# A change to a kernel

A Trainium2 kernel in Tile. Each change is traced through the code before it is run; then its result is given, and at the end why.

## The inputs

From the reference program:

~~~python
D_MODEL = 1024
BATCH = 1
SEQ = 128
DEPTH = 1
DEC_BATCH = 1
DEC_SEQ = 1024
PAST_LEN = 128
GRID_W = 64
D_RNN = 1024
N_LRU_HEADS = 4
LRU_HEAD_DIM = D_RNN // N_LRU_HEADS
LRU_C = 8.0
CONV_W = 4
CONV_LEFT = 2
CONV_RIGHT = 1
D_FNET = 512
N_FNET_GROUPS = 8
FNET_GROUP_DIM = D_FNET // N_FNET_GROUPS
N_IN = 2 * D_RNN + D_FNET + 2 * D_MODEL
D_FF = ((8 * D_MODEL + 3 * 256 - 1) // (3 * 256)) * 256
EPS = 1e-6
kernel_name = "hybrid_rglru_fnet_diffusion_step"
_drawn_inputs = setup_inputs
def setup_inputs(seed: int = 0) -> dict:
    key = jax.random.key(seed)
    ks = jax.random.split(key, 26)
    f32 = jnp.float32
    nrm = lambda k, s, sc: jax.random.normal(k, s, f32) * sc
    u = jax.random.uniform(ks[15], (DEPTH, 2, D_RNN), f32, minval=0.9, maxval=0.999)
    a0 = u ** (1.0 / LRU_C)
    lru_lambda = jnp.log(a0) - jnp.log1p(-a0)
    return {
        "x_prompt": nrm(ks[0], (BATCH, SEQ, D_MODEL), 1.0),
        "x_sample": nrm(ks[1], (DEC_BATCH, DEC_SEQ, D_MODEL), 1.0),
        "state_lru": nrm(ks[2], (DEC_BATCH, DEPTH, 2, D_RNN), 0.5),
        "c": nrm(ks[3], (DEC_BATCH, D_MODEL), 1.0),
        "c_ctx": nrm(ks[4], (D_MODEL,), 1.0),
        "norm1_g": 1.0 + nrm(ks[5], (DEPTH, D_MODEL), 0.02),
        "norm2_g": 1.0 + nrm(ks[6], (DEPTH, D_MODEL), 0.02),
        "ada_w": nrm(ks[7], (DEPTH, D_MODEL, 6 * D_MODEL), 0.02),
        "ada_b": nrm(ks[8], (DEPTH, 6 * D_MODEL), 0.02),
        "w_in": nrm(ks[9], (DEPTH, D_MODEL, N_IN), D_MODEL ** -0.5),
        "b_in": nrm(ks[10], (DEPTH, N_IN), 0.02),
        "conv_w": nrm(ks[11], (DEPTH, CONV_W, D_RNN), CONV_W ** -0.5),
        "conv_b": nrm(ks[12], (DEPTH, D_RNN), 0.02),
        "lru_wa": nrm(ks[13], (DEPTH, 2, N_LRU_HEADS, LRU_HEAD_DIM, LRU_HEAD_DIM), LRU_HEAD_DIM ** -0.5),
        "lru_ba": nrm(ks[14], (DEPTH, 2, D_RNN), 0.02),
        "lru_wx": nrm(ks[16], (DEPTH, 2, N_LRU_HEADS, LRU_HEAD_DIM, LRU_HEAD_DIM), LRU_HEAD_DIM ** -0.5),
        "lru_bx": nrm(ks[17], (DEPTH, 2, D_RNN), 0.02),
        "lru_lambda": lru_lambda,
        "w_lru_out": nrm(ks[18], (DEPTH, D_RNN, D_MODEL), D_RNN ** -0.5),
        "w_fnet_out": nrm(ks[19], (DEPTH, D_FNET, D_MODEL), D_FNET ** -0.5),
        "w_out": nrm(ks[20], (DEPTH, D_MODEL, D_MODEL), D_MODEL ** -0.5),
        "ffn_w_in": nrm(ks[21], (DEPTH, D_MODEL, 2 * D_FF), D_MODEL ** -0.5),
        "ffn_w_out": nrm(ks[22], (DEPTH, D_FF, D_MODEL), D_FF ** -0.5),
        "final_g": 1.0 + nrm(ks[23], (D_MODEL,), 0.02),
    }
def setup_inputs(seed=0):
    import zlib
    import numpy as np
    out = dict(_drawn_inputs(seed))
    spreads = {}
    factors = {'norm1_g': 4.608, 'norm2_g': 7.801, 'lru_ba': 8.0, 'lru_bx': 7.469, 'final_g': 2.907}
    for name, (base, spread) in spreads.items():
        noise = np.random.default_rng([zlib.crc32(name.encode()), seed]).standard_normal(out[name].shape)
        drawn = base * np.exp(spread * noise) if base else spread * noise
        out[name] = __import__('jax').numpy.asarray(drawn.astype(out[name].dtype))
    for name, factor in factors.items():
        out[name] = (out[name] * factor).astype(out[name].dtype)
    return out
~~~

## The kernel

This version passes the check below. Parts that the changes do not touch are left out, as marked.

~~~python
import math
import sys
from contextlib import ExitStack
import numpy as np
import concourse.bass as bass
import concourse.tile as tile
from concourse import mybir
from concourse._compat import with_exitstack
F32 = mybir.dt.float32
F32R = mybir.dt.float32r
AF = mybir.ActivationFunctionType
ALU = mybir.AluOpType
PSUM = bass.MemoryType.PSUM
DRAM = bass.MemoryType.DRAM
P = 128
D = 1024
KD = D // P
LAT = 1024
CTX = 128
T = LAT + CTX
CH = T // 3
H = T // 2
# ... lines 23 to 30 stand in the diff
EPS = 1e-6
NT = 33
MARGIN = 2.0
_VECS = [("n1g", 8), ("n2g", 8), ("fg", 8), ("b_in", 36), ("cw", 32), ("cb", 8), ("ba", 16), ("bx", 16),
         ("lam", 16), ("st", 16), ("ada_b", 48), ("c", 16)]
VOFF, NV = {}, 0
# ... lines 37 to 39 left out
def v3(ap):
    return ap.rearrange("p (c n) -> p c n", c=3)
class Step:
    def __init__(self, t, pe, post=None, pieces=(), pre=None, before=None, quiet=False):
        self.t, self.pe, self.post, self.pieces, self.pre, self.before = t, pe, post, list(pieces), pre, before
        self.quiet, self.after = quiet, None
# ... lines 46 to 52 stand in the diff
    lp = ctx.enter_context(tc.tile_pool(name="lp", bufs=4))
    tp = ctx.enter_context(tc.tile_pool(name="tp", bufs=NT))
    sm = ctx.enter_context(tc.tile_pool(name="sm", bufs=2))
    psa = ctx.enter_context(tc.tile_pool(name="psa", bufs=2, space=PSUM))
    dr = ctx.enter_context(tc.tile_pool(name="dr", bufs=1, space=DRAM))
    pools, open_pools = {}, {}
    def open_pool(key, *defs, **kw):
        for g in reversed(open_pools.pop(key, [])):
            g.__exit__(None, None, None)
        gs = [tc.tile_pool(name=n, bufs=b, reuse_waits="tile", **kw) for n, b in defs]
        for (n, _), g in zip(defs, gs):
            pools[n.rstrip("0123456789")] = g.__enter__()
        open_pools[key] = gs
    def close_pools():
        for key in list(open_pools):
            open_pool(key)
    scope = {"w": 0}
    def scope_w(n):
        scope["w"] = n
        open_pool("w", *([("wraw%d" % n, 4), ("who%d" % n, 5)] if n == 1 else [("wraw%d" % n, 3), ("whl%d" % n, 3)]))
# ... lines 73 to 75 left out
    held = []
# ... lines 77 to 79 left out
    def TT(name, dt=F32, shape=(P, T)):
        t = tp.tile(list(shape), dt, name=name, tag="T")
        held.append(t)
        return t
    def LL(name, shape=(P, T)):
        return lp.tile(list(shape), F32, name=name, tag="L")
    def Z(name="z"):
        return pools["psz"].tile([P, 3, 512], F32, name=name, tag="z")
    def G(name="g"):
        return pools["psg"].tile([P, 2, 512], F32, name=name, tag="g")
    def A(name="a"):
        return psa.tile([P, 512], F32, name=name, tag="a")
# ... lines 92 to 94 left out
    sgb_d = dr.tile([KD, P, T], F32, name="sgb_d")
    gbob_d = dr.tile([KD, P, T], F32, name="gbob_d")
# ... lines 97 to 116 left out
    def V(name, i=0, n=1):
# ... lines 118 to 140 left out
    pieces, scopes = [], []
    state = {"dma": 0, "prep": 0}
    raws, hls = {}, {}
    class Item:
        def __init__(self, dma, prep, scope):
            self.dma, self.prep, self.scope = dma, prep, scope
    def raw_tile():
        return pools["wraw"].tile([P, 1024], F32, name="wr", tag="wr")
    def piece_dma(i):
        src = pieces[i]
# ... lines 151 to 156 left out
    cost = {"A": 0.0, "D": 0.0}
    def piece_prep(i):
        if isinstance(pieces[i], Item):
            hls[i] = pieces[i].prep()
            return
        r = raws.pop(i)
        h = pools["whl"].tile([P, 2, 1024], F32R, name="hl", tag="hl")
        nc_a.copy(h[:, 0], r)
        nc_v.tensor_sub(h[:, 1], r, h[:, 0].bitcast(F32))
        hls[i] = h
        cost["A"] += 1.1
        cost["D"] += 1.25
    def advance(dma_to, prep_to):
        end = next((i for i in range(state["prep"], len(pieces)) if scopes[i] != scope["w"]), len(pieces))
        prep_to = min(prep_to, end)
        dma_to = min(dma_to, end)
        while state["prep"] < prep_to:
            if state["dma"] <= state["prep"]:
                piece_dma(state["dma"])
                state["dma"] += 1
            piece_prep(state["prep"])
            state["prep"] += 1
# ... lines 179 to 186 stand in the diff
            for i, (w, xx) in enumerate(passes):
                for c in range(3):
                    nc_t.matmul(ps[:, c, :CH], w, xx[:, c * CH:(c + 1) * CH],
                                start=(k == first and i == 0), stop=(k == last and i == 2))
    def split(src, hi, lo, eng=None):
        (eng or nc_v.tensor_copy)(hi, src)
        nc_v.tensor_sub(lo, src, hi.bitcast(F32))
    def token_tiles(lo, hi):
        out = []
        for a in range(lo, hi, P):
            n = min(P, hi - a)
            out.append((a + n - P, P - n, a, n))
        return out
    def stat_mean(acc, *spans):
        st = A("st")
        for t, (a, _, _, _) in enumerate(q for s in spans for q in token_tiles(*s)):
            nc_t.matmul(st[:, 2 * t:2 * t + 2], acc[:, a:a + P], omean[:], start=True, stop=True)
# ... lines 204 to 212 left out
    def stat_bcast(rr, dst, skip=None):
# ... lines 214 to 226 left out
        nc_v.tensor_tensor(na, nl, lam, op=ALU.min)
# ... lines 228 to 230 left out
        nc_v.tensor_scalar(e2, ey, 2.0, None, op0=ALU.add)
# ... lines 232 to 244 left out
        nc_v.tensor_scalar(pm, nl, 0.0, None, op0=ALU.max)
        nc_v.scalar_tensor_tensor(spp, ser, 2.0, pm, op0=ALU.mult, op1=ALU.add)
        nc_v.tensor_scalar(spn, spp, -8.0, None, op0=ALU.mult)
        nc_v.tensor_scalar(spp, spp, 8.0, None, op0=ALU.mult)
    hhi, hlo = [None] * KD, [None] * KD
    def ada_split(q):
        hl = []
# ... lines 252 to 261 left out
        ps = A("adaps")
# ... lines 263 to 304 left out
    bg = []
    def drain(n=0):
        while len(bg) > n:
            bg.pop(0)[0]()
    def zpost_sigmoid_spill(dst, bi):
        def post(ps, m):
            s = TT("sg")
            nc_a.activation(v3(s[:]), ps[:, :, :CH], AF.Sigmoid, bias=V("b_in", bi + m))
            nc_p.dma_start(dst[m], s[:])
            cost["A"] += 1.3
        return post
    def zstep(piece, post, m, hi=None, lo=None, free=False):
        box = {}
        def pe(hl):
            ps = Z()
            box["ps"] = ps
            mm3(ps, hl[0], lambda k: k, range(KD), hi or hhi, lo or hlo, 0, KD - 1)
            if free:
                (hi or hhi).clear()
                (lo or hlo).clear()
# ... lines 325 to 366 left out
    def xr_post(ps, b):
# ... lines 368 to 370 left out
        bias = V("b_in", b)
# ... lines 372 to 375 left out
        cw = [V("cw", 8 * k + b) for k in range(4)]
# ... lines 377 to 389 left out
    def gate_steps(b):
        box = {}
        steps = []
        hd = b // 2
        for g in range(4):
            def pe(hl, g=g):
                ps = Z()
                box["ps"] = ps
                if g == 0:
                    box["hl"] = hl[0]
                mm3(ps, box["hl"], lambda k, g=g: 2 * g + k - 2 * hd, (2 * hd, 2 * hd + 1), xchi, xclo,
                    2 * hd, 2 * hd + 1)
            def post(g=g):
                t = TT(f"g{b}_{g}")
                d = g // 2
                nc_a.activation(v3(t[:]), box["ps"][:, :, :CH], AF.Sigmoid,
                                bias=V("ba" if g % 2 == 0 else "bx", 8 * d + b))
                box["g", g] = t
                cost["A"] += 1.3
                if g == 3:
                    bg.extend(lru_tasks(b, box))
                    if b % 2 == 1:
                        for q in (b - 1, b):
                            del xchi[q], xclo[q]
            steps.append(Step(2.95, pe, post, [gatew[b // 2, b % 2]] if g == 0 else [], quiet=g < 3))
        return steps
    def lru_tasks(b, box):
# ... lines 417 to 437 left out
        def f_scan(d):
# ... lines 439 to 444 left out
            else:
# ... lines 446 to 449 left out
                nc_v.tensor_tensor_scan(rv(sq[d], LAT, T), rv(a[d], LAT, T), rv(r[d], LAT, T), 0.0,
                                        op0=ALU.mult, op1=ALU.add)
                nc_v.tensor_copy(stt[:, 8 + b:9 + b], sq[d][:, LAT:LAT + 1])
        def f_rec():
            nc_v.tensor_add(sq[0], sq[0], sq[1])
        def f_p():
            nc_v.tensor_mul(sq[0], sq[0], e["gel"])
            nc_p.dma_start(p_d[b], sq[0][:])
            del xc[b]
            for q in (a, sq, r, gi):
                q.clear()
            box.clear()
            e.clear()
        seq = [(f_load, 0, 0)]
        for f, ca, cd in ((f_exp, 1.35, 0), (f_tanh, 1.35, 0), (f_ix, 0, 1.35), (f_sq, 0, 0.7), (f_m2, 0, 1.35),
                          (f_sqrt, 1.3, 0), (f_scan, 0, 3.1)):
            for d in range(2):
                seq.append(((lambda f=f, d=d: f(d)), ca, cd))
        seq.append((f_rec, 0, 1.35))
        seq.append((f_p, 0, 1.35))
        return seq
# ... lines 471 to 489 stand in the diff
                    rh = hl_k[:, 0, (k % 4) * 256:(k % 4) * 256 + 256]
                    rl = hl_k[:, 1, (k % 4) * 256:(k % 4) * 256 + 256]
                    th, tl = hhi[k][:, t * P:(t + 1) * P], hlo[k][:, t * P:(t + 1) * P]
                    nc_t.matmul(ps, th, rh, start=(k == 0), stop=False)
                    nc_t.matmul(ps, th, rl, start=False, stop=False)
                    nc_t.matmul(ps, tl, rh, start=False, stop=(k == KD - 1))
# ... lines 496 to 502 stand in the diff
                nc_v.tensor_add(xs[t // 4][:, t % 4:t % 4 + n, :], z, bias.to_broadcast([P, n, 256]))
            cost["D"] += 3.5
# ... lines 505 to 633 stand in the diff
            t = LL("pl")
            nc_s.dma_start(t[:], p_d[k])
            lbox["p", k] = t
        def g(k):
            if k + 1 < KD:
# ... lines 639 to 646 stand in the diff
        q = lbox.pop(("gbob", m))
        nc_v.tensor_mul(v3(s[:]), ps[:, :, :CH], v3(s[:]))
        nc_v.tensor_add(s, s, q)
        for h in range(2):
            sc = s[:, h * H:(h + 1) * H]
            t = mx[h][m] = TT("mx", F32R, (P, 2, H))
            nc_a.copy(t[:, 0], sc)
            nc_v.tensor_sub(t[:, 1], sc, t[:, 0].bitcast(F32))
        cost["D"] += 4.2
        cost["A"] += 1.4
    x2 = [None] * KD
    acc2 = {}
    def resid(dst, ps, gq, m, src, lo, hi):
        e = min(hi, LAT)
        nc_v.scalar_tensor_tensor(dst[:, lo:e], ps[:, :e - lo], mods[:, gq, 0, m:m + 1], src[:, lo:e],
                                  op0=ALU.mult, op1=ALU.add)
        if e < hi:
            nc_v.scalar_tensor_tensor(dst[:, e:hi], ps[:, e - lo:hi - lo], mods[:, gq, 1, m:m + 1], src[:, e:hi],
                                      op0=ALU.mult, op1=ALU.add)
# ... lines 666 to 669 left out
    def accum_sq(m, lo, hi, add, new=None):
# ... lines 671 to 679 left out
    def mm_half(ps, w, ks, xs, first=True, last=True):
# ... lines 681 to 688 left out
    def wo_step(m, half):
        box = {}
# ... lines 691 to 704 left out
        def post():
            src = lbox.pop(("x", m, half))
# ... lines 707 to 721 left out
        def pre():
# ... lines 723 to 732 left out
    def norm2_bcast(half):
# ... lines 734 to 739 left out
        dst, skip = [], []
# ... lines 741 to 754 left out
        def f(k):
            norm2_scale(k, 0)
            t = bop[k] = TT("b1", F32R, (P, 2, H))
            o = x2[k][:, :H]
            nc_a.activation(t[:, 0], o, AF.Identity, bias=mods[:, 1, 0, k:k + 1])
            nc_v.scalar_tensor_tensor(t[:, 1], o, mods[:, 1, 0, k:k + 1], t[:, 0].bitcast(F32), op0=ALU.add,
                                      op1=ALU.subtract)
            norm2_shift(k, 0)
        return [((lambda k=k: f(k)), 1.6, 1.6) for k in (1, 5, 2, 6, 3, 7, 0, 4)]
    def norm2_tasks1():
        def f(q):
            for k in (q, q + 4):
                norm2_scale(k, 1)
                norm2_shift(k, 1)
            b12, b2 = x2[q][:, H:], x2[q + 4][:, H:]
            t = b22[q] = TT("b22", F32R, (P, 2, H))
            nc_a.copy(t[:, 0], b2)
            nc_v.tensor_sub(x2[q][:, :H], b12, x2[q][:, :H])
            nc_v.tensor_sub(b12, b2, b12)
            nc_v.tensor_sub(t[:, 1], b2, t[:, 0].bitcast(F32))
        def g(q):
            b2 = x2[q + 4][:, H:]
            nc_v.tensor_sub(b2, b2, x2[q][:, :H])
            nc_v.tensor_sub(x2[q + 4][:, :H], x2[q + 4][:, :H], b2)
            for k in (q, q + 4):
                thi[k] = TT("thi", F32R, (P, 2, H))
                tlo[k] = TT("tlo", F32R, (P, 2, H))
                split(two(x2[k][:]), thi[k], tlo[k][:], nc_a.copy)
                x2[k] = None
# ... lines 784 to 788 left out
        def f(k):
            if name == "B11":
                return bop[k][:, 0], bop[k][:, 1]
            if name == "B21":
                return bop[k + 4][:, 0], bop[k + 4][:, 1]
            if name == "B22":
                return b22[k][:, 0], b22[k][:, 1]
            q, c = {"T1": (k, 0), "T3": (k, 1), "T4": (k + 4, 0), "T2": (k + 4, 1)}[name]
            return thi[q][:, c], tlo[q][:, c]
# ... lines 798 to 803 left out
    def unit_items(j, rest):
# ... lines 805 to 812 left out
        def parts(src):
# ... lines 814 to 843 left out
        tail = [Item(no, lambda: parts(un.x[:, 512:]), 1), Item(no, lambda: parts(un.x[:, 0:512]), 1),
                Item(no, lambda: parts(un.a2[:, 512:]), 1), Item(no, s4_, 1)]
        return s2 + tail if rest else head + s2 + a12 + tail
    def unit_steps(j, rest=None, W=None):
# ... lines 848 to 851 left out
            def pe(hl):
                if first:
                    setattr(un, grp, G())
                w = hl[0]
                mm_half(getattr(un, grp), lambda e, k: w[:, e, k * P:(k + 1) * P], range(4), x_of(x), first)
# ... lines 857 to 868 left out
            nc_v.tensor_add(two(un.w1[:, 0:H]), ps("be"), two(un.w1[:, 0:H]))
# ... lines 870 to 897 left out
        for n, item in zip(order, items):
            grp, x, first, post = todo[n]
# ... lines 900 to 913 left out
    def fo_step(gi, m):
# ... lines 915 to 917 left out
        box = {}
        def pe(hl):
            ps = Z()
            box["ps"] = ps
            if m % per == 0:
                fbox["w"] = hl[0]
            mm3(ps, fbox["w"], lambda j: (m % per) * n + j - js[0], js, shi, slo, js[0], js[-1])
        def post():
            resid2(x2[m], box["ps"], 3, m, x2[m])
            resid(x2[m], box["ps"][:, 2, :], 3, m, x2[m], 768, T)
            cost["D"] += 1.6
            nxt = GRPS[gi + 1]
            if m % 2 == 0 and m // 2 < len(nxt):
                s_load(nxt[m // 2])
            if m % 2 == 1 and m // 2 < len(nxt):
                s_split(nxt[m // 2])
            if m == KD - 1:
                for j in js:
                    del shi[j], slo[j]
        def pre():
# ... lines 938 to 940 left out
        return Step(1.47 * n, pe, post, [w_ff[gi - 1, m // 2] if n == 4 else w_ff2[m // 4]] if m % per == 0 else [],
                    pre=pre)
    SPANS = ((640, T), (0, CH), (CH, 640))
    def last_step(si, ms):
        lo, hi = SPANS[si]
        js = GRPS[-1]
        box = {}
# ... lines 948 to 969 left out
        def post():
            for b, m in enumerate(ms):
                resid(x2[m], box["ps"][:, b, :], 3, m, x2[m], lo, hi)
            for m in ms:
                accum_sq(m, lo, hi, nc_v.tensor_add if (si == 2 and m > 5) or (si == 1 and m > 5) else nc_p.tensor_add, TT)
        return Step(0.0, pe, post, [w_ff[len(GRPS) - 2, q] for q in range(3)] if si == 0 and ms[0] == 0 else [])
    def final_bcast(si):
        lo, hi = SPANS[si]
        a = A("bc")
        nb["bc"] = a
        stat_bcast(nb["rr"], [a[:, t * P:(t + 1) * P] for t in range((hi - lo) // P)])
    def final_out(si, groups=((0,), (1,), (2,), (3,), (4,), (5,), (6,), (7,)), bc=None):
        lo, hi = SPANS[si]
        bc = nb["bc"] if bc is None else bc
        for ks in groups:
            t = TT("yt", shape=(P, len(ks), hi - lo))
            for i, k in enumerate(ks):
                nc_v.scalar_tensor_tensor(t[:, i], x2[k][:, lo:hi], V("fg", k), bc[:, :hi - lo], op0=ALU.mult,
                                          op1=ALU.mult)
            nc_s.dma_start(y_out[ks[0]:ks[-1] + 1, :, lo:hi].rearrange("k p n -> p k n"), t[:])
    steps = []
    for m in range(KD):
        steps.append(zstep(w_in[8 + m], yr_post, m))
    gbp = zpost_sigmoid_spill(sgb_d, 28)
    gap = zpost_sigmoid_spill(sga_d, 20)
# ... lines 995 to 1001 stand in the diff
        steps.append(g())
# ... lines 1003 to 1014 stand in the diff
        s.pre = lambda m=m: (load_l(("sga", m), sga_d[m]), load_l(("gbob", m), gbob_d[m]))
        oa.append(s)
    oa[0].before = drain
    steps += oa
    wo1 = [wo_step(m, 0) for m in range(KD)]
    wo1[0].before = lambda: open_pool("z", ("psg1", 3), space=PSUM)
    wo1[6].cap, wo1[7].cap = 1, 0
    steps += wo1
    wo2 = [wo_step(m, 1) for m in (7, 6, 5, 0, 1, 2, 3, 4)]
    wo2[0].cap, wo2[1].cap = 0, 1
    wo2[1].before = lambda: norm2_sum(0)
    p1 = wo2[1].pe
    wo2[1].pe = lambda hl: (p1(hl), norm2_bcast(0))
    wo2[2].before = lambda: (bg.extend(norm2_tasks0()), drain(7))
    for q, n in ((3, 5), (4, 4), (5, 3), (6, 2), (7, 0)):
        wo2[q].before = lambda n=n: drain(n)
    for q in wo2:
        q.quiet = True
    steps += wo2
    pu = [unit_steps(j, None, (lambda: TT("w1")) if j > 1 else (lambda: LL("w1"))) for j in range(NPRE)]
    order = [(0, 1), (1, 1), (0, 2), (1, 2), (2, 1), (3, 1), (2, 2), (4, 1), (3, 2), (5, 1), (4, 2), (5, 2)]
    pre_items = {}
    for i, (j, n) in enumerate(order):
# ... lines 1038 to 1046 left out
        elif i < 10:
            st.before = lambda n=9 - i: drain(n)
        steps.append(st)
    steps[-1].before = drain
# ... lines 1051 to 1073 left out
    for gi, js in enumerate(GRPS):
        if gi + 1 < len(GRPS):
            for m in range(KD):
                steps.append(fo_step(gi, m))
            if gi == 0:
                steps[-KD].before = lambda: open_pool("z", ("psz2", 2), space=PSUM)
            continue
        for si in range(3):
            ss = [last_step(si, ms) for ms in ((0, 1, 2), (3, 4, 5), (6, 7))]
            if si == 0:
                ss[0].before = acc2.clear
            elif si == 1:
                ss[1].before = lambda: nb.update(rr=stat_sum(acc2["a"], *SPANS[0]))
                q1 = ss[1].pe
                ss[1].pe = lambda hl, p1=q1: (p1(hl), final_bcast(0))
                ss[2].before = lambda: final_out(0)
            else:
                q1 = ss[1].pe
                ss[1].pe = lambda hl, p1=q1: (p1(hl), final_bcast(1))
                ss[2].before = lambda: final_out(1, [(0, 1), (2, 3)])
            steps += ss
    ends = []
    for s in steps:
        pieces.extend(s.pieces)
# ... lines 1098 to 1105 stand in the diff
    x_load(0, 1)
    zz = [None] * 4
    accs = {}
    def square(k):
        if k == 0:
            accs["a"] = LL("acc")
            nc_a.activation(accs["a"], x[0], AF.Square)
        else:
            sq = LL("sq")
            nc_a.activation(sq, x[k], AF.Square)
            (nc_p if k < 6 else nc_v).tensor_add(accs["a"], accs["a"], sq)
    def bias_row(q0):
        ps = A("bw")
        for q in (q0, q0 + 1):
            n = 0
            for k in range(KD):
                for i in range(2):
                    nc_t.matmul(ps[:4, (q - q0) * P:(q - q0 + 1) * P], b4[:, k, :], hls[q][:, i, k * P:(k + 1) * P],
# ... lines 1124 to 1145 left out
    ps = ada_mm(ada_split(1))
# ... lines 1147 to 1189 left out
    for k in range(KD):
# ... lines 1191 to 1195 left out
        if k == 3:
            row = bias_row(2)
            zc.append(TT("zc"))
            nc_v.tensor_mul(v3(zc[2][:]), zz[2][:, :, :CH], v3(bct[:]))
            del hls[2]
# ... lines 1201 to 1204 left out
    zc.append(TT("zc"))
    nc_v.tensor_mul(v3(zc[3][:]), zz[3][:, :, :CH], v3(bct[:]))
    for q in range(2):
        nc_v.tensor_mul(zc[q], zc[q], bct)
    for q in range(4):
        block_out(q, zc[q])
    zc.clear()
    zz.clear()
    del hls[3], bct, rr, st, row
    bg.append((softplus, 0, 5.0))
    bg.extend(ada_tasks())
    tP = 0.0
    cost["A"] = cost["D"] = 10.0
    for i in range(4, len(steps)):
        s = steps[i]
        if i + 1 < len(steps) and steps[i + 1].pre is not None and not getattr(steps[i + 1], "pd", False):
            steps[i + 1].pd = True
            steps[i + 1].pre()
        prep_to = ends[i] + s.cap
        advance(prep_to + (5 if scope["w"] == 1 else 2), prep_to)
        if s.before is not None:
            s.before()
        hl = [hls[q] for q in range(ends[i] - len(s.pieces), ends[i])]
        s.pe(hl)
        for q in list(hls):
            if q < ends[i]:
                del hls[q]
        del hl
        cost["A"] = max(cost["A"], tP)
        cost["D"] = max(cost["D"], tP)
# ... lines 1235 to 1244 left out
        if s.after is not None:
            s.after()
        steps[i] = None
    nc_p.dma_start(st_out, stt[:])
# ... lines 1249 to 1256 left out
def _dft(n):
    j = np.arange(n)
    th = 2.0 * np.pi * ((j[:, None] * j[None, :]) % n) / n
    return np.cos(th), -np.sin(th)
def _consts():
    c16, s16 = _dft(16)
    c64, s64 = _dft(64)
# ... lines 1264 to 1274 stand in the diff
def _cols(v):
    v = np.asarray(v).reshape(-1, P)
    return v.T
def kernel(**inputs):
    import concourse.bacc as _bacc
# ... lines 1280 to 1282 left out
    g = {k: np.asarray(v) for k, v in inputs.items()}
    xs = np.concatenate([g["x_sample"][0], g["x_prompt"][0]], axis=0)
    xT = xs.T.reshape(KD, P, T)
    c2 = np.stack([g["c"][0], g["c_ctx"]], axis=0)
    vecs = np.concatenate([
# ... lines 1288 to 1290 left out
        c2.reshape(2, KD, P).transpose(2, 1, 0).reshape(P, 16)], axis=1)
    aw = g["ada_w"][0]
    ada1 = aw[:, :2048].reshape(4, 2, P, 2, 4, 256).transpose(4, 0, 2, 1, 3, 5).reshape(4, 4, P, 2, 512)
    ada2 = aw.T.reshape(6, 8, P, D)
    w_in = g["w_in"][0]
    w_xf = w_in[:, 2048:2560].reshape(2, 4, P, 2, 256).transpose(3, 0, 2, 1, 4).reshape(2, 2, P, 1024)
# ... lines 1297 to 1311 stand in the diff
    nc = _bacc.Bacc("TRN2", target_bir_lowering=False, num_devices=1)
    arrays, args = {}, []
    for name, a in arrs.items():
        a = np.ascontiguousarray(a)
        arrays[f"in_{name}_dram"] = a
        args.append(nc.dram_tensor(f"in_{name}_dram", a.shape, _mybir.dt.from_np(a.dtype), kind="ExternalInput").ap())
    for i, shape in enumerate([(KD, P, T), (P, 16)]):
        args.append(nc.dram_tensor(f"out_{i}_dram", shape, F32, kind="ExternalOutput").ap())
# ... lines 1320 to 1322 left out
    yT = r.results[0]["out_0_dram"].reshape(D, T)
    y = np.ascontiguousarray(yT.T)
    st = r.results[0]["out_1_dram"].reshape(P, 2, KD).transpose(1, 2, 0).reshape(1, 1, 2, D)
    return (y[LAT:].reshape(1, CTX, D), y[:LAT].reshape(1, LAT, D), np.ascontiguousarray(st))
~~~

## The check

Each version is built for the chip and then run in the instruction-level simulator with its race detector on. The run must end, and the outputs must be finite and agree with the reference within bounds. A version can fail by a data race, a semaphore race, a deadlock, NaN or inf, wrong values, a read of memory that it has not written, or a refusal by the build. The simulator fills memory that was never written with NaN and refuses most reads of bytes that still belong to an earlier tile. Tile gives a tile its slot at its first write; tiles of one tag take their slots in the order in which the code first writes them, while other ready work may be reordered; a deadlock over slots is found when the kernel is built. The race detector takes semaphore waits and drains, with what follows from them, as order. Queue order serves between TensorE's matmuls and transposes, except in the row-tile case below; on another engine it does not order a compute instruction's write after an earlier compute instruction's read, whatever the distance. It also counts as data races, when nothing orders them, two engines on one PSUM bank and 32-partition quadrant, reads included; two matmuls from different row tiles of one tiling mode into one bank and quadrant; and two Pool instructions in which different Q7 cores both read or both write the same 16 partitions, the cores being counted from each operand's start partition. A wait on an engine's compute instruction covers its earlier compute instructions. Most reads of SBUF or PSUM bytes last written under another tensor's name are refused, padding included.

## Change 1, to the kernel above

~~~diff
--- before.py
+++ after.py
@@ -23,8 +23,9 @@
 HC = H // 2
 NPRE = 6
 NW = 33
-ND = 16 * NW
-NF = ND + CTX
+NC = 34
+C2 = 2 * NC
+NF = 8 * NW + NC
 FF = 2816
 NJ = FF // P
 GRPS = [[0, 1]] + [list(range(s, s + 4)) for s in range(2, NJ, 4)]
@@ -46,7 +47,7 @@
         self.cap = 3 - max(1, len(self.pieces))
 @with_exitstack
 def kernel_body(ctx: ExitStack, tc: tile.TileContext, xT, vecs, cbc, bfb, ada1, ada2, w_in, w_xf, gatew,
-                         w_lru, w_fnet, w_out, w_uv, w_ff, w_ff2, dftc, dftx, identd, y_out, st_out):
+                         w_lru, w_fnet, w_fnq, w_out, w_uv, w_ff, w_ff2, dftc, dftx, identd, y_out, st_out):
     nc = tc.nc
     nc_v, nc_a, nc_p, nc_t, nc_s = nc.vector, nc.scalar, nc.gpsimd, nc.tensor, nc.sync
     cst = ctx.enter_context(tc.tile_pool(name="cst", bufs=1))
@@ -179,8 +180,13 @@
         while state["dma"] < dma_to:
             piece_dma(state["dma"])
             state["dma"] += 1
+    woven = []
+    def weave():
+        for f in woven.pop(0) if woven else ():
+            f()
     def mm3(ps, hl, wk, ks, xhi, xlo, first, last):
         for k in ks:
+            weave()
             whi = hl[:, 0, wk(k) * P:(wk(k) + 1) * P]
             wlo = hl[:, 1, wk(k) * P:(wk(k) + 1) * P]
             passes = ((whi, xhi[k]), (whi, xlo[k]), (wlo, xhi[k]))
@@ -471,19 +477,23 @@
     fx = {}
     F = {}
     fhi, flo = [None] * 4, [None] * 4
+    nyq = {}
     def xf_before():
         drain()
-        fx["dc"] = TT("dc", shape=(P, 900))
+        fx["dc"] = TT("dc", shape=(P, 836))
         nc_s.dma_start(fx["dc"][:], dftc)
-        fx["dx"] = TT("dx", shape=(P, 768))
-        nc_s.dma_start(fx["dx"][:, :256], dftx)
-        nc_s.dma_start(fx["dx"][:, 256:], bfb[0:1, :].to_broadcast([P, 512]))
+        fx["dx"] = TT("dx", shape=(P, 968))
+        nc_s.dma_start(fx["dx"][:, :456], dftx)
+        nc_s.dma_start(fx["dx"][:, 456:], bfb[0:1, :].to_broadcast([P, 512]))
+        fx["uc"] = TT("uc", shape=(P, 4, 2 * C2))
+        fx["vb"] = TT("vb", shape=(P, 2, 4, P))
     def xf_step(hf):
         box = {}
         def pe(hl):
             zs = [Z(), Z()]
             box["zs"] = zs
             for t in range(9):
+                weave()
                 ps = zs[t // 6][:, (t % 6) // 2, (t % 2) * 256:(t % 2) * 256 + 256]
                 for k in range(KD):
                     hl_k = hl[k // 4]
@@ -496,7 +506,7 @@
         def post():
             xs = [TT(f"X{hf}{q}", shape=(P, 4, 256)) for q in range(3)]
             fx["X", hf] = xs
-            bias = fx["dx"][:, None, 256 + 256 * hf:512 + 256 * hf]
+            bias = fx["dx"][:, None, 456 + 256 * hf:712 + 256 * hf]
             for t in range(0, 9, 2):
                 n = 2 if t < 8 else 1
                 z = box["zs"][t // 6][:, (t % 6) // 2, :n * 256].rearrange("p (a b) -> p a b", a=n)
@@ -505,129 +515,215 @@
             box.clear()
         return Step(23.5, pe, post, [w_xf[hf, 0], w_xf[hf, 1]], before=xf_before if hf == 0 else None)
     def dft_a(ct):
-        def pe(hl):
+        c0 = (ct % 2) * P
+        def part(q):
             X = fx["X", ct // 2]
-            c0 = (ct % 2) * P
-            u = TT("u", shape=(P, 2, NW, 16))
-            uv = u.rearrange("p c w r -> p c r w")
-            for q in range(4):
-                ps = A()
-                for e in range(2):
-                    i = 2 * q + e
-                    nc_t.matmul(ps[:, e * 4 * NW:(e + 1) * 4 * NW], X[i // 4][:, i % 4, c0:c0 + P],
-                                fx["dc"][:, 0:4 * NW], start=True, stop=True)
-                pv = ps[:, :8 * NW].rearrange("p (e c r w) -> p c e r w", e=2, c=2, r=2)
-                for c in range(2):
-                    o = uv[:, c, 4 * q:4 * q + 4, :].rearrange("p (e r) w -> p e r w", e=2)
-                    (nc_v.tensor_copy if c else nc_a.copy)(o, pv[:, c])
-            fx["U", ct] = u
-            uc = TT("uc", shape=(P, 256))
+            if q == 0:
+                fx["U", ct] = TT("u", shape=(P, 2, NW, 16))
+            uv = fx["U", ct].rearrange("p c w r -> p c r w")
             ps = A()
-            nc_t.matmul(ps[:, :256], X[2][:, 0, c0:c0 + P], fx["dx"][:, 0:256], start=True, stop=True)
-            nc_v.tensor_copy(uc, ps[:, :256])
-            fx["Uc", ct] = uc
+            for e in range(2):
+                i = 2 * q + e
+                nc_t.matmul(ps[:, e * 4 * NW:(e + 1) * 4 * NW], X[i // 4][:, i % 4, c0:c0 + P],
+                            fx["dc"][:, 0:4 * NW], start=True, stop=True)
+            pv = ps[:, :8 * NW].rearrange("p (e c r w) -> p c e r w", e=2, c=2, r=2)
+            for c in range(2):
+                o = uv[:, c, 4 * q:4 * q + 4, :].rearrange("p (e r) w -> p e r w", e=2)
+                (nc_v.tensor_copy if c else nc_a.copy)(o, pv[:, c])
+            cost["A"] += 0.5
+            cost["D"] += 0.5
+        def ctx_part():
+            X = fx["X", ct // 2]
+            ps = A()
+            nc_t.matmul(ps[:, :2 * C2], X[2][:, 0, c0:c0 + P], fx["dx"][:, 0:2 * C2], start=True, stop=True)
+            nc_v.tensor_copy(fx["uc"][:, ct, :], ps[:, :2 * C2])
             if ct % 2 == 1:
                 del fx["X", ct // 2]
-            cost["A"] += 2.0
-            cost["D"] += 2.4
-        return Step(2.6, pe)
+            cost["D"] += 0.4
+        return [lambda q=q: part(q) for q in range(4)] + [ctx_part]
     def dft_b(ct):
-        def pe(hl):
-            u = fx.pop(("U", ct)).rearrange("p c w r -> p c (w r)")
-            va = TT("va", shape=(P, 4, 256))
-            vb = TT("vb", shape=(P, 256))
+        def part(q):
+            pair, o = ct // 2, ct % 2
+            u = fx["U", ct].rearrange("p c w r -> p c (w r)")
             dc = fx["dc"]
-            for q in range(3):
-                ps = A()
-                n = 2 if q < 2 else 1
-                m = P if q < 2 else 16
-                for e in range(n):
-                    j = 2 * q + e
-                    o = ps[:m, e * 256:(e + 1) * 256]
-                    nc_t.matmul(o, u[:, 0, P * j:P * j + m], dc[:, 132:388], start=True, stop=False)
-                    nc_t.matmul(o, u[:, 1, P * j:P * j + m], dc[:, 388:644], start=False, stop=True)
-                if q < 2:
-                    (nc_a.copy if q else nc_v.tensor_copy)(va[:, 2 * q:2 * q + 2, :],
-                                                           ps[:].rearrange("p (e n) -> p e n", e=2))
-                else:
-                    nc_v.tensor_copy(vb[:m, :], ps[:m, :256])
-            fx["V", ct] = (va, vb)
-            cost["A"] += 0.7
-            cost["D"] += 1.1
-        return Step(4.3, pe)
-    def dft_c(ct):
-        def pe(hl):
-            va, vb = fx.pop(("V", ct))
-            uc = fx.pop(("Uc", ct))
-            f = TT(f"F{ct}", shape=(P, NF))
-            F[ct] = f
+            if o == 0 and q < 2:
+                fx["va", pair, q] = TT("va", shape=(P, 2, 4, P))
+            n = 2 if q < 2 else 1
+            m = P if q < 2 else 16
+            dst = fx["va", pair, q] if q < 2 else fx["vb"][:, pair:pair + 1]
+            ps = A()
+            pv = ps.rearrange("p (e i n) -> p e i n", e=2, i=2)
+            for e in range(n):
+                j = 2 * q + e
+                for i in range(2):
+                    nc_t.matmul(pv[:m, e, i, :], u[:, i, P * j:P * j + m], dc[:, 132 + i * P:132 + (i + 1) * P],
+                                start=True, stop=True)
+            nc_a.copy(dst[:m, :, 0:2, o * 64:o * 64 + 64], pv[:m, :n, :, 0:64])
+            nc_v.tensor_copy(dst[:m, :, 2:4, o * 62:o * 62 + 62], pv[:m, :n, :, 64:126])
+            for i in range(2):
+                nc_v.tensor_copy(dst[:m, :, 3 - i, 124 + 2 * o:126 + 2 * o], pv[:m, :n, i, 126:128])
+            if q == 2:
+                del fx["U", ct]
+            cost["A"] += 0.5
+            cost["D"] += 0.9
+        return [lambda q=q: part(q) for q in range(3)]
+    def dft_c(pair, odd):
+        def grid_part():
+            f = F[pair, odd] = LL("F", (P, 2, NF))
             dc = fx["dc"]
-            fr = f[:, :ND].rearrange("p (r w) -> p r w", w=NW)
+            re, im = (3, 2) if odd else (0, 1)
             ps = A()
             for e in range(4):
+                va = fx["va", pair, e // 2]
                 o = ps[:, e * P:(e + 1) * P]
-                nc_t.matmul(o, va[:, e, 0:P], dc[:, 644:772], start=True, stop=False)
-                nc_t.matmul(o, va[:, e, P:256], dc[:, 772:900], start=False, stop=True)
-            nc_a.copy(fr[:, :, 0:32].rearrange("p r (j w) -> p j r w", j=4),
-                      ps[:].rearrange("p (j r w) -> p j r w", j=4, w=8))
+                nc_t.matmul(o, va[:, e % 2, re, :], dc[:, 580:708], start=True, stop=False)
+                nc_t.matmul(o, va[:, e % 2, im, :], dc[:, 708:836], start=False, stop=True)
+            pv = ps[:].rearrange("p (j h r w) -> p h j r w", j=4, h=2, w=8)
+            for h in range(2):
+                (nc_v.tensor_copy if h else nc_a.copy)(
+                    f[:, h, :8 * NW].rearrange("p (r w) -> p r w", w=NW)[:, :, 0:32].rearrange(
+                        "p r (j w) -> p j r w", j=4), pv[:, h])
+            cost["A"] += 0.5
+            cost["D"] += 0.5
+        def rest_part():
+            f = F.pop((pair, odd))
+            dc, dx, vb, uc = fx["dc"], fx["dx"], fx["vb"], fx["uc"]
+            re, im = (3, 2) if odd else (0, 1)
             ps = A()
             o = ps[:, :16]
-            nc_t.matmul(o, vb[:16, 0:P], dc[:16, 644:772:8], start=True, stop=False)
-            nc_t.matmul(o, vb[:16, P:256], dc[:16, 772:900:8], start=False, stop=True)
-            o = ps[:, 64:192]
-            nc_t.matmul(o, dc[:, 132:260], uc[:, 0:P], start=True, stop=False)
-            nc_t.matmul(o, dc[:, 388:516], uc[:, P:256], start=False, stop=True)
-            nc_v.tensor_copy(fr[:, :, 32:33], ps[:, :16].rearrange("p (r w) -> p r w", w=1))
-            nc_v.tensor_copy(f[:, ND:NF], ps[:, 64:192])
-            cost["A"] += 0.7
-            cost["D"] += 0.7
-        return Step(2.6, pe)
-    def f_split():
-        fx.clear()
-        for ct in range(4):
-            fhi[ct] = TT(f"fhi{ct}", F32R, (P, NF))
-            flo[ct] = TT(f"flo{ct}", F32R, (P, NF))
-            split(F.pop(ct), fhi[ct], flo[ct], nc_a.copy)
-        cost["A"] += 4.4
-        cost["D"] += 5.2
+            nc_t.matmul(o, vb[:16, pair, re, :], dc[:16, 580:708:8], start=True, stop=False)
+            nc_t.matmul(o, vb[:16, pair, im, :], dc[:16, 708:836:8], start=False, stop=True)
+            o = ps[:, 64:64 + C2]
+            if odd:
+                seq = [(dx[:, 136 + 62 * (1 - t):264 + 62 * (1 - t)], uc[:, 2 * pair + t, C2:]) for t in range(2)]
+                seq += [(dx[:, 326 + 2 * (1 - t):454 + 2 * (1 - t)], uc[:, 2 * pair + t, :C2]) for t in range(2)]
+            else:
+                seq = [(dc[:, 388 + 64 * (1 - t):516 + 64 * (1 - t)], uc[:, 2 * pair + t, :C2]) for t in range(2)]
+            for i, (w, xx) in enumerate(seq):
+                nc_t.matmul(o, w, xx, start=(i == 0), stop=(i == len(seq) - 1))
+            for h in range(2):
+                nc_v.tensor_copy(f[:, h, :8 * NW].rearrange("p (r w) -> p r w", w=NW)[:, :, 32:33],
+                                 ps[:, 8 * h:8 * h + 8].rearrange("p (r w) -> p r w", w=1))
+            nc_v.tensor_copy(f[:, :, 8 * NW:], ps[:, 64:64 + C2].rearrange("p (h n) -> p h n", h=2))
+            if odd:
+                for r in (0, 32, 64):
+                    nc_s.dma_start(nyq["f"][r + 4 * pair:r + 4 * pair + 4], f[124:128])
+            i = 2 * pair + odd
+            fhi[i] = TT(f"fhi{i}", F32R, (P, 2, NF))
+            flo[i] = TT(f"flo{i}", F32R, (P, 2, NF))
+            split(f, fhi[i], flo[i], nc_a.copy)
+            if odd:
+                for q in range(2):
+                    del fx["va", pair, q]
+                if pair == 1:
+                    fx.clear()
+                    x_, r = nyq["x"], nyq.pop("f")
+                    nc_a.copy(x_[:72], r[:72])
+                    nc_v.tensor_sub(x_[32:40], r[32:40], x_[32:40].bitcast(F32))
+            cost["A"] += 1.0
+            cost["D"] += 1.5
+        return [grid_part, rest_part]
+    def nyq_before():
+        nyq["x"] = TT("nqx", F32R, (P, 2, NF))
+        nyq["f"] = TT("nqf", F32, (P, 2, NF))
+        nc_p.memset(nyq["f"][:72], 0.0)
+        r = LL("nqr", (P, 1024))
+        nc_p.memset(r[:72], 0.0)
+        for o in (0, 32, 64):
+            nc_s.dma_start(r[o:o + 8], w_fnq)
+        w = nyq["w"] = TT("nqw", F32R, (P, 1024))
+        nc_a.copy(w[:72], r[:72])
+        nc_v.tensor_sub(w[64:72], r[64:72], w[64:72].bitcast(F32))
+        cost["A"] += 1.1
+        cost["D"] += 1.2
     lbox = {}
     def load_l(key, src):
         t = LL("ld")
         nc_s.dma_start(t[:], src)
         lbox[key] = t
-    def ob_step(m):
+    ob_op = {}
+    def ob_item(m):
         box = {}
-        def pe(hl):
-            ps = Z()
-            box["ps"] = ps
-            for k in range(4):
-                w = [[hl[0][:, e, (4 * r + k) * P:(4 * r + k + 1) * P] for e in range(2)] for r in range(2)]
-                parts = [(0, 0, lambda f: f[:, 0:10 * NW], 10 * NW), (0, 1, lambda f: f[:, 10 * NW:], NF - 10 * NW),
-                         (1, 2, lambda f: f[:, :ND].rearrange("p (r w) -> p r w", w=NW)[:, :, 1:NW], 512)]
-                for r, c, cols, n in parts:
-                    for i, (we, x_) in enumerate(((0, fhi), (0, flo), (1, fhi))):
-                        nc_t.matmul(ps[:, c, :n], w[r][we], cols(x_[k]),
-                                    start=(k == 0 and i == 0), stop=(k == 3 and i == 2))
-        def post():
-            g = TT("gbob")
-            s = lbox.pop(("sgb", m))
+        def dma():
+            box["r"] = []
+            for i in range(2):
+                r = raw_tile()
+                nc_s.dma_start(r[:], w_fnet[m + i])
+                box["r"].append(r)
+        def prep():
+            h = pools["whl"].tile([P, 2, 1024], F32R, name="hl", tag="hl")
+            s = LL("fe", (P, 1024))
+            for i, r in enumerate(box["r"]):
+                nc_v.tensor_add(s[:, 512 * i:512 * i + 256], r[:, 0:256], r[:, 256:512])
+                nc_v.tensor_sub(s[:, 512 * i + 256:512 * i + 512], r[:, 512:768], r[:, 768:1024])
+            box.clear()
+            nc_a.copy(h[:, 0], s)
+            nc_v.tensor_sub(h[:, 1], s, h[:, 0].bitcast(F32))
+            cost["A"] += 1.1
+            cost["D"] += 3.0
+            return h
+        return Item(dma, prep, 0)
+    def ob_steps(m):
+        box = {}
+        def part(odd, hl):
+            w = ob_op[m // 2]
             ps = box["ps"]
-            grid = lambda t: t[:, :LAT].rearrange("p (r w) -> p r w", w=64)
-            g3, s3 = grid(g), grid(s)
-            nc_v.tensor_mul(g3[:, 0:10, 0:NW], ps[:, 0, :10 * NW].rearrange("p (r w) -> p r w", w=NW),
-                            s3[:, 0:10, 0:NW])
-            nc_v.tensor_mul(g3[:, 10:16, 0:NW], ps[:, 1, :6 * NW].rearrange("p (r w) -> p r w", w=NW),
-                            s3[:, 10:16, 0:NW])
-            nc_v.tensor_mul(g[:, LAT:], ps[:, 1, 6 * NW:6 * NW + CTX], s[:, LAT:])
-            pv = ps[:, 2, :].rearrange("p (r w) -> p r w", w=32)[:, :, :31]
-            nc_v.tensor_mul(g3[:, 15:0:-1, 63:32:-1], pv[:, 1:16, :], s3[:, 15:0:-1, 63:32:-1])
-            nc_v.tensor_mul(g3[:, 0:1, 63:32:-1], pv[:, 0:1, :], s3[:, 0:1, 63:32:-1])
-            nc_p.dma_start(gbob_d[m], g[:])
-            cost["D"] += 2.2
+            for k in range(2):
+                for i, (we, x_) in enumerate(((0, fhi), (0, flo), (1, fhi))):
+                    o = (m % 2) * 512 + odd * 256 + k * P
+                    for c in range(2):
+                        nc_t.matmul(ps[:, c, :NF], w[:, we, o:o + P], x_[2 * k + odd][:, c, :],
+                                    start=(not odd and k == 0 and i == 0), stop=(odd == 1 and k == 1 and i == 2),
+                                    skip_group_check=odd == 1)
+        def pe_e(hl):
+            if m % 2 == 0:
+                ob_op[m // 2] = hl[0]
+            box["ps"] = Z()
+            part(0, hl)
+            for c in range(2):
+                nc_t.matmul(box["ps"][:, c, :NF], nyq["w"][:72, m * P:(m + 1) * P], nyq["x"][:72, c, :], start=False,
+                            stop=True)
+        def post_e():
+            box["e"] = TT("eb", shape=(P, 2, NF))
+            nc_a.copy(box["e"], box["ps"][:, :2, :NF])
+            cost["A"] += 0.8
+        def pe_o(hl):
+            part(1, hl)
+            if m % 2 == 1:
+                del ob_op[m // 2]
             if m == KD - 1:
                 fhi.clear()
                 flo.clear()
-        return Step(5.9, pe, post, [w_fnet[m]], pre=lambda: load_l(("sgb", m), sgb_d[m]))
+                nyq.clear()
+        def post_o():
+            g = TT("gbob")
+            s = lbox.pop(("sgb", m))
+            ps, eb = box["ps"], box["e"]
+            half = lambda t: t[:, :LAT].rearrange("p (h r w) -> p h r w", h=2, w=64)
+            rows = lambda t: t[:, :2, :8 * NW].rearrange("p h (r w) -> p h r w", w=NW)
+            ctx_ = lambda t: t[:, :2, 8 * NW:NF]
+            n = LAT + C2
+            d = TT("df", shape=(P, 16 * NW + C2))
+            nc_v.scalar_tensor_tensor(d[:, :16 * NW].rearrange("p (h n) -> p h n", h=2), eb[:, :, :8 * NW], 2.0,
+                                      ps[:, :2, :8 * NW], op0=ALU.mult, op1=ALU.subtract)
+            nc_v.scalar_tensor_tensor(d[:, 16 * NW:].rearrange("p (h n) -> p h n", h=2), ctx_(eb), 2.0, ctx_(ps),
+                                      op0=ALU.mult, op1=ALU.subtract)
+            for h in range(2):
+                nc_v.tensor_mul(half(g)[:, h, :, 0:NW], rows(ps)[:, h], half(s)[:, h, :, 0:NW])
+            nc_v.tensor_mul(g[:, LAT:n].rearrange("p (h n) -> p h n", h=2), ctx_(ps),
+                            s[:, LAT:n].rearrange("p (h n) -> p h n", h=2))
+            dv = d[:, :16 * NW].rearrange("p (r w) -> p r w", w=NW)[:, :, 1:32]
+            grid = lambda t: t[:, :LAT].rearrange("p (r w) -> p r w", w=64)
+            g3, s3 = grid(g), grid(s)
+            nc_v.tensor_mul(g3[:, 15:0:-1, 63:32:-1], dv[:, 1:16, :], s3[:, 15:0:-1, 63:32:-1])
+            nc_v.tensor_mul(g3[:, 0:1, 63:32:-1], dv[:, 0:1, :], s3[:, 0:1, 63:32:-1])
+            k = CTX - C2
+            nc_v.tensor_mul(g[:, n:][:, ::-1], d[:, 16 * NW + 1:16 * NW + 1 + k], s[:, n:][:, ::-1])
+            nc_p.dma_start(gbob_d[m], g[:])
+            cost["D"] += 3.2
+            box.clear()
+        return (Step(1.95, pe_e, post_e, [ob_item(m)] if m % 2 == 0 else []),
+                Step(1.65, pe_o, post_o, pre=lambda: load_l(("sgb", m), sgb_d[m])))
     phi, plo = [None] * KD, [None] * KD
     def p_tasks():
         def f(k):
@@ -639,8 +735,8 @@
                 f(k + 1)
             phi[k] = TT(f"phi{k}", F32R)
             plo[k] = TT(f"plo{k}", F32R)
-            split(lbox.pop(("p", k)), phi[k], plo[k])
-        return [((lambda: f(0)), 0, 0)] + [((lambda k=k: g(k)), 0, 2.1) for k in range(KD)]
+            split(lbox.pop(("p", k)), phi[k], plo[k], nc_a.copy)
+        return [((lambda: f(0)), 0, 0)] + [((lambda k=k: g(k)), 1.2, 1.4) for k in range(KD)]
     mx = [[None] * KD, [None] * KD]
     def oa_post(ps, m):
         s = lbox.pop(("sga", m))
@@ -995,7 +1091,7 @@
     gs = [zstep(w_in[28 + m], gbp, m) for m in range(KD)] + [zstep(w_in[20 + m], gap, m, free=m == KD - 1) for m in range(KD)]
     def g():
         return gs.pop(0)
-    steps += [g() for _ in range(4)]
+    steps += [g() for _ in range(3)]
     for hd in range(4):
         steps.append(zstep(w_in[2 * hd], xr_post, 2 * hd))
         steps.append(zstep(w_in[2 * hd + 1], xr_post, 2 * hd + 1))
@@ -1003,12 +1099,27 @@
         steps.extend(gate_steps(2 * hd))
         steps.append(g())
         steps.extend(gate_steps(2 * hd + 1))
-    steps += [xf_step(0), g(), dft_a(0), xf_step(1), dft_b(0), dft_a(1), g(), dft_c(0), dft_b(1), dft_a(2), g(), dft_c(1), dft_b(2), dft_a(3), dft_c(2), dft_b(3), dft_c(3)]
-    gs[0].before = f_split
-    steps += gs
-    ob = [ob_step(m) for m in range(KD)]
-    ob[0].before = lambda: bg.extend(p_tasks())
-    steps += ob
+    xf0, xf1 = xf_step(0), xf_step(1)
+    da = [dft_a(ct) for ct in range(4)]
+    db = [dft_b(ct) for ct in range(4)]
+    dc = [[dft_c(pair, odd) for odd in range(2)] for pair in range(2)]
+    one = lambda fs: [[f] for f in fs]
+    steps += [xf0, g(), xf1]
+    xf1.before = lambda: woven.extend(one(da[0] + da[1][:4]))
+    tail = gs[:]
+    gs.clear()
+    tail[0].before = lambda: woven.extend([[da[1][4], db[0][0]]] + one(db[0][1:] + db[1] + da[2][:2]))
+    tail[1].before = lambda: (nyq_before(), woven.extend(one(da[2][2:4]) + [[da[2][4], da[3][0]]] + one(da[3][1:4])
+                                                         + [[da[3][4], dc[0][0][0]], [dc[0][0][1]]]))
+    tail[2].before = lambda: woven.extend(one(dc[0][1] + db[2] + db[3]))
+    tail[3].before = lambda: woven.extend(one(dc[1][0] + dc[1][1]))
+    steps += tail
+    ob = [ob_steps(m) for m in range(KD)]
+    ob[0][0].before = lambda: bg.extend(p_tasks())
+    steps.append(ob[0][0])
+    for m in range(1, KD):
+        steps += [ob[m][0], ob[m - 1][1]]
+    steps.append(ob[-1][1])
     oa = []
     for m in range(KD):
         s = zstep(w_lru[m], oa_post, m, phi, plo, m == KD - 1)
@@ -1098,8 +1209,8 @@
         ends.append(len(pieces))
     past = False
     for q in pieces:
-        past = past or isinstance(q, Item)
-        scopes.append(1 if isinstance(q, Item) else 2 if past else 0)
+        past = past or isinstance(q, Item) and q.scope == 1
+        scopes.append(q.scope if isinstance(q, Item) else 2 if past else 0)
     advance(2, 0)
     nc_v.tensor_add(sel, ident[:4, 0:2], ident[:4, 2:4])
     ada_load(1)
@@ -1264,11 +1375,13 @@
     c128, s128 = _dft(128)
     i2 = np.eye(2)
     a = [np.kron(i2, c64[:, :NW]), np.kron(i2, s64[:, :NW])]
-    cc, sc = np.kron(i2, c64), np.kron(i2, s64)
+    even, odd, nyq = np.kron(i2, c64[:, :32]), np.kron(i2, s64[:, 1:32]), np.kron(i2, c64[:, 32:33])
+    z = lambda n: np.zeros((P, n))
     cw, sw = [np.einsum("wv,rs->wrsv", np.eye(8), m).reshape(P, P) / 256.0 for m in (c16, -s16)]
-    dftc = np.concatenate(a + [cc, sc, -sc, cc, cw, sw], axis=1).astype(np.float32)
-    dftx = (np.concatenate([c128, s128], axis=1) / math.sqrt(128 * 64)).astype(np.float32)
-    return dftc, dftx, np.eye(P, dtype=np.float32)
+    dftc = np.concatenate(a + [even, odd, nyq, even, -odd, nyq, z(64), even, z(64), cw, sw], axis=1)
+    r = math.sqrt(128 * 64)
+    dftx = np.concatenate([c128[:, :C2] / r, s128[:, :C2] / r, z(62), -odd, z(66), z(126), nyq, z(2)], axis=1)
+    return dftc.astype(np.float32), dftx.astype(np.float32), np.eye(P, dtype=np.float32)
 def _blocks(w):
     k, n = w.shape
     return w.reshape(k // P, P, n // P, P).transpose(2, 1, 0, 3).reshape(n // P, P, k)
@@ -1297,15 +1410,21 @@
     w4 = np.stack([g["lru_wa"][0, 0], g["lru_wx"][0, 0], g["lru_wa"][0, 1], g["lru_wx"][0, 1]])
     gatew = w4.reshape(4, 4, 2, P, 2, P).transpose(1, 4, 3, 0, 2, 5).reshape(4, 2, P, 1024)
     wn = g["w_fnet_out"][0]
-    mirror = np.array([64 * q + (-r) % 64 for q in range(8) for r in range(64)])
-    w_fnet = np.concatenate([_blocks(wn), _blocks(wn[mirror])], axis=2)
+    rows = lambda f, q, n: np.concatenate([f(64 * g) for g in range(4 * q, 4 * q + 4)] + [np.zeros((n, D), wn.dtype)])
+    zero = np.zeros((1, D), wn.dtype)
+    parts = [[rows(lambda o: wn[o:o + 32], q, 0) for q in range(2)],
+             [rows(lambda o: np.concatenate([zero, wn[o + 63:o + 32:-1]]), q, 0) for q in range(2)],
+             [rows(lambda o: wn[o + 1:o + 32], q, 4) for q in range(2)],
+             [rows(lambda o: wn[o + 63:o + 32:-1], q, 4) for q in range(2)]]
+    w_fnet = np.concatenate([_blocks(np.concatenate(p)) for p in parts], axis=2)
+    w_fnq = wn[32::64]
     wf = g["ffn_w_out"][0]
     w_ff = wf[256:].reshape(5, 4, P, 4, 2, P).transpose(0, 3, 2, 4, 1, 5).reshape(5, 4, P, 1024)
     w_ff2 = wf[:256].reshape(2, P, 2, 4, P).transpose(2, 1, 3, 0, 4).reshape(2, P, 1024)
     dftc, dftx, ident = _consts()
     arrs = {
         "xT": xT, "vecs": vecs, "cbc": c2, "bfb": g["b_in"][0][2048:2560].reshape(1, 512), "ada1": ada1, "ada2": ada2,
-        "w_in": _blocks(w_in), "w_xf": w_xf, "gatew": gatew, "w_lru": _blocks(g["w_lru_out"][0]), "w_fnet": w_fnet,
+        "w_in": _blocks(w_in), "w_xf": w_xf, "gatew": gatew, "w_lru": _blocks(g["w_lru_out"][0]), "w_fnet": w_fnet, "w_fnq": w_fnq,
         "w_out": _blocks(g["w_out"][0]), "w_uv": _blocks(g["ffn_w_in"][0]), "w_ff": w_ff, "w_ff2": w_ff2,
         "dftc": dftc, "dftx": dftx, "ident": ident,
     }
~~~

### Trace

1. The diff, hunk by hunk.
- Constants: `NC = 34`, `C2 = 68`, `NF = 8*33+34 = 298`. Signature: `w_fnq`.
- `mm3` and `xf_step` call `weave()`, which runs queued DFT parts.
- `xf_before`: `dc` 836 columns, `dx` 968, new `uc` and `vb` (tag T).
- `dft_a/b/c` become part lists using `A()` (two banks), F on tag L, and `nyq` tiles on tag T.
- `ob_step` becomes `ob_item` (two `wr`, one `hl`, one L) plus an even step and an odd step sharing one Z.
- `p_tasks` splits with ScalarE. The step order, piece scopes, host DFT tables and host weights change.

2. Does every woven part run, and after its inputs? `xf1` has 9 trips and receives 5+4 = 9 entries. Each tail zstep has 8 trips: tail[0] gets 1+2+3+2 = 8, tail[1] gets 2+1+3+1+1 = 8, tail[2] gets 2+3+3 = 8, tail[3] gets 4. The g steps used are 3+8+1 = 12 of 16, so `tail` has four. X0 is last read by `da[1][4]`, the first entry of tail[0]. X1 comes from `xf1`'s post. `dc[0][0]` follows `db[1]` and `da[1][4]`; `dc[1]` follows `db[3]` in tail[2] and `da[3][4]` in tail[1]. Nothing is left over or early.

3. Do the table offsets agree? `dftc`: 132, +128 = 260, +128 = 388, +192 = 580, +128 = 708, +128 = 836. `dftx`: 68+68 = 136, +62 = 198, +62 = 260, +66 = 326, +126 = 452, +2 = 454, +2 = 456. The bias starts at 456, where the broadcast DMA writes. For odd t=0, `dx[198:326]` puts -odd in columns 0..61; for t=1, `dx[136:264]` puts it in 62..123. The Nyquist windows 328:456 and 326:454 put it in 124..125 and 126..127. Even windows 452:580 and 388:516 land at 0 and 64. All agree.

4. Are the real and imaginary components right? `pv[..., 0]` holds U0 times [even, odd, nyq] and `pv[..., 1]` holds U1 times [even, -odd, nyq]. Components 2 and 3 get U0·odd and -U1·odd. The `3 - i` copy puts U0·nyq in 3 and U1·nyq in 2. With `re, im = (3, 2)`, real is -U1·odd and U0·nyq, and imaginary is U0·odd and U1·nyq, matching the complex product. Even rows use 0 and 1. Widths 2·64 and 2·62+4 fill all 128 columns, so no column of `va` or of `vb[:16]` is unwritten when used as weights.

5. Does the weight fold match? Host rows are 4·32 = 128 for even and 4·31+4 = 128 for odd. `wn[o+63:o+32:-1]` has 31 rows, 63 down to 33. The item adds 0:256 to 256:512 and subtracts 768:1024 from 512:768. The index `(m%2)*512 + odd*256 + k*P` selects those blocks, with `x_[2*k+odd]`. Odd rows 124..127 meet zero weights. The Nyquist rows go to `4*pair` and `wn[32::64]` has eight rows in that order: 4·pair + 2·o + j is the group number.

6. Is the K=72 operand initialised? Both memsets cover partitions 0:72 before the DMAs. Rows 0:8 are hi·hi, 32:40 are x lo against w hi, 64:72 are x hi against w lo, and other rows are zero. The subtracts start at 32 or 64 with all operands in one quadrant, and the `nyq["f"]` DMAs precede `nyq.pop("f")`. No unwritten byte is read.

7. Does the even sum survive in PSUM? `start` is true only for the first even matmul in each of banks c=0 and c=1. The 72-row matmul has `start=False, stop=True`; ScalarE copies banks 0 and 1; the odd matmuls have `start=False`. The Trainium skill's PSUM page says that such a matmul adds where the bit is set, that engine reads leave the bits, and that a synchronised read of a partial sum is allowed. The copy is tracked per bank, so the odd write waits for it. `d = 2*eb - ps` gives E-O. Each vector instruction has at most one PSUM input. `e1` runs before `o0`, so two Z tiles live, equal to the pool's two.

8. Do the mirrored outputs cover the tile? Direct columns are 0..32, mirrored ones 63..33 from `dv` 1..31; rows are 15..1 and 0. Context 0..67 is direct; 60 columns, 1092..1151, come reversed from d columns 529..588. `d` has 596. The `[:, ::-1]` form denotes a negative step as `63:32:-1` does. `g` is complete before its store.

9. Can slots lock? At e2 (cap 2) item 3's `hl` is the fourth while `ob_op[0]` is read until o1. That copy waits for o1's matmuls, which need neither item 3 nor its L tile, so there is no cycle. At the end of the tail, tag T holds 16 hidden operands, 4 tables, 2 `va`, 8 splits and 3 Nyquist tiles: 33 against `NT = 33`, and the hidden operands free as tail[3] proceeds. It fits exactly.

10. Tag L has four slots. During ob: one sgb (two at `o6`), one fe, two p tiles at most. Before `oa[0]`'s drain, sga0, gbob0, sga1 and gbob1 have been loaded. A p load left for that drain would need a slot that only oa's post frees, while oa needs every phi. Whether background tasks finish within the 16 ob steps depends on the left-out lines 1235-1244. Estimated VectorE cost without them is 3.2+1.5 per m against 3.6 of TensorE, so this cannot be closed on the printed lines, nor shown to fail.

11. Are weights and scopes consistent? `ob_item` carries scope 0, and `past` turns on only at scope 1, so the `w_lru` pieces stay in scope 0 with pool `whl`. Argument order puts `w_fnq` after `w_fnet` on both sides.

12. Weighing: counts, offsets, algebra and PSUM bits all close. The riskiest new access is the odd accumulation onto a bank ScalarE has read, closed by `start=(not odd and k == 0 and i == 0)` with the tracked read. What remains is the L-slot question of step 10, a possible deadlock resting on unseen pacing. The forecast is a pass.

Verdict before the run: it passes the check (chance of passing: 77 in 100).

### Result

The version deadlocked.

~~~text
DeadlockException: Deadlock detected!
Tile a_4864 (needed by I-4865, InstMatmult from kernel.py::538) is waiting for a slot of tag 'a' (without tag= or offset=, a tile's tag is its name) of pool 'psa' (bufs=2); all of that tag's slots are held by a_4836, a_4850.
Tile wr_4822 (needed by I-4823, InstDMACopy from kernel.py::651) is waiting for a slot of tag 'wr' (without tag= or offset=, a tile's tag is its name) of pool 'wraw0' (bufs=3); all of that tag's slots are held by wr_4671, wr_4673, wr_4820.
If the tiles on a line above must be live at the same time, raise bufs= for their tag or give some of them another tag.
  line 1439, in kernel: with _tile.TileContext(nc) as tc:
~~~

## Trying a fix

Line 651 is `ob_item`'s load, line 538 is `ctx_part`'s matmul. `ob_item` takes two `wr` tiles and `advance` loads two pieces ahead: item 0 took `wr_4671`, `wr_4673`, item 1 took `wr_4820`, so `wr_4822` waits for item 0's `prep`. That comes in `tail[2]`'s `advance`, and the `tensor_add` and `tensor_sub` in it that free `wr_4671` stand, in the order of the code, behind `tail[1]`'s evacuations on VectorE. `tail[1]` stops at `a_4864` behind `a_4836`, `a_4850`, whose copies likely stand behind the `nqw` copy, fed by sync loads after the blocked one. One repair is to bound items to three slots. Loading the second half inside `prep` does so without SBUF space, unlike a fourth buffer. Step 10's L shortage is a similar wait on later work; a drain before the `oa` loads closes it.

~~~diff
--- before.py
+++ after.py
@@ -645,14 +645,15 @@
     def ob_item(m):
         box = {}
+        def load(i):
+            r = raw_tile()
+            nc_s.dma_start(r[:], w_fnet[m + i])
+            return r
         def dma():
-            box["r"] = []
-            for i in range(2):
-                r = raw_tile()
-                nc_s.dma_start(r[:], w_fnet[m + i])
-                box["r"].append(r)
+            box["r"] = load(0)
         def prep():
             h = pools["whl"].tile([P, 2, 1024], F32R, name="hl", tag="hl")
             s = LL("fe", (P, 1024))
-            for i, r in enumerate(box["r"]):
+            for i in range(2):
+                r = load(1) if i else box.pop("r")
                 nc_v.tensor_add(s[:, 512 * i:512 * i + 256], r[:, 0:256], r[:, 256:512])
                 nc_v.tensor_sub(s[:, 512 * i + 256:512 * i + 512], r[:, 512:768], r[:, 768:1024])
@@ -1117,4 +1118,5 @@
     ob = [ob_steps(m) for m in range(KD)]
     ob[0][0].before = lambda: bg.extend(p_tasks())
+    ob[-1][0].before = drain
     steps.append(ob[0][0])
     for m in range(1, KD):
~~~

Before an item's `prep`, only its first half and the next item's are loaded; the second half makes three `wr` tiles, and later loads wait only for adds already written. At the early drain, L holds one sgb and two p tiles, and tag T about 30 of 33. The fourth `hl` at the third even step waits for `o1`, which does not need it. A hidden slot or value fault in the large change remains the main risk. Chance of passing: 72 in 100.

The patched version passed the check.

The run confirms that the patch cures the wait on tag `wr`, in the simulator and not on a chip. It no longer loads each item's second half ahead of that item's `prep`. "later loads wait only for adds already written" is false: an item's `tensor_sub`, and a `w_lru` piece's copy and subtraction, read the tile too. The drain guesses at left-out pacing and may order more than needed; no run tested it alone. `advance` could instead count tiles.

## Why change 1 failed

The rule that decides the case comes from the slot rules: a tile's first write waits for a slot, and if the reads that would free it stand behind that wait on the engines and cannot be reordered ahead of it, no order exists. The prefetch distance counts pieces, so the tiles per piece decide whether the pool suffices. Before the change each `w_fnet` piece was one tile, two pieces ahead needed two of the three slots, and no zstep had `nyq_before` or woven evacuations. The message names the two waiting tiles with their instructions and tags, and the holders of the slots; that the evacuations of `a_4836` and `a_4850` stand behind the `nqw` copy is inferred from the printed order of the code.

On a chip. The build stops while the instructions are being ordered, so no program exists and nothing reaches a chip.

The trace in hindsight. Step 9 went wrong. It asked "Can slots lock?" and counted `hl` and tag T, but never tag `wr`, although step 1 had noted "two `wr`". Step 6 checked `nyq_before` for written bytes, quadrants and the order before `nyq.pop("f")`, and did not ask what its sync DMAs stand behind, or what ScalarE and VectorE work stands behind its copy and subtraction.

Step 9's "no cycle" for the fourth `hl` holds in the patched version, which keeps that prefetch and passed. Step 2's count of woven parts is right; with the printed lists it puts the `ctx_part` at which the message stops, `da[2][4]`, in the third trip of `tail[1]`. Step 12 carries step 9's omission on, where it says that what remains is the L-slot question.

Step 10's doubt about L slots is not what the message reports. The patched version drains the p splits before the last even step, so its pass does not show whether they would have finished in time without that line.

To carry over. When a prefetched piece starts taking more than one staging tile, multiply the prefetch distance by tiles per piece and compare it with the pool's `bufs`. Then check which DMAs and copies are issued behind the one that has to wait.
